# A change to a kernel

A Trainium2 kernel in raw Bass. Each change is traced through the code before it is run; then its result is given, and at the end why.

## The inputs

From the reference program:

~~~python
D_MODEL = 1024
BATCH = 1
SEQ = 256
DEPTH = 2
N_A_LAYERS = DEPTH // 2
N_B_LAYERS = DEPTH - N_A_LAYERS
RMS_EPS = 1e-6
RET_HEADS = D_MODEL // 256
RET_QK_DIM = D_MODEL // RET_HEADS
RET_V_DIM = 2 * D_MODEL // RET_HEADS
RET_IN_WIDTH = 6 * D_MODEL
RET_CHUNK = 128
RET_ROT_BASE = 10000.0
GN_EPS = 1e-6
ATT_HEADS = 16
ATT_HEAD_DIM = D_MODEL // ATT_HEADS
DIL_GROUPS = ((128, 1), (512, 4), (2048, 16))
N_GROUPS = 3
ATT_BLOCK = 128
ROPE_THETA = 500000.0
ROPE_DIMS = ATT_HEAD_DIM // 4
Q_WIDTH = N_GROUPS * ATT_HEADS * ATT_HEAD_DIM
D_FF = 2816
CONV_WIDTH = 3
MEM_LEN = 256
EPS = 1e-6
GLA_HEADS = 4
GLA_DV = 96
GLA_DK = 48
GLA_QK = GLA_HEADS * GLA_DK
GLA_WIDTH = GLA_HEADS * GLA_DV
GLA_GATE_RANK = 16
GLA_TAU = 16.0
GLA_CHUNK = 64
CONV_WIDTH_2 = 256
CONV_K = 3
MLA_HEADS = 6
MLA_NOPE = 64
MLA_ROPE = 32
MLA_V = 64
MLA_Q_RANK = 256
MLA_KV_RANK = 256
MLA_WIDTH = MLA_HEADS * MLA_V
ROPE_BASE = 10000.0
Q_BLOCK = 128
D_MIX = GLA_WIDTH + CONV_WIDTH_2 + MLA_WIDTH
def setup_inputs(seed=0):
    out = dict(first_inputs(seed))
    for name, value in second_inputs(seed + 1).items():
        if name != "x":
            out[name + "_2"] = value
    return out
def setup_inputs(seed=0):
    import zlib
    import numpy as np
    out = dict(_drawn_inputs(seed))
    spreads = {}
    factors = {'kv_norm': 3.264,
     'norm_ffn_post': 2.89,
     'ffn_conv_b': 2.833,
     'norm_mix_2': 4.492,
     'gla_b_gate_2': 44.078,
     'gla_norm_2': 64.0,
     'mla_q_norm_2': 8.0,
     'mla_kv_norm_2': 8.0,
     'norm_xattn_2': 29.041,
     'norm_mem_2': 27.652,
     'norm_final_2': 7.945}
    for name, (base, spread) in spreads.items():
        noise = np.random.default_rng([zlib.crc32(name.encode()), seed]).standard_normal(out[name].shape)
        drawn = base * np.exp(spread * noise) if base else spread * noise
        out[name] = __import__('jax').numpy.asarray(drawn.astype(out[name].dtype))
    for name, factor in factors.items():
        out[name] = (out[name] * factor).astype(out[name].dtype)
    return out
~~~

## The kernel

This version passes the check below. Parts that the changes do not touch are left out, as marked.

~~~python
from contextlib import ExitStack
import numpy as np
import concourse.bass as bass
from concourse import mybir
ALU = mybir.AluOpType
ACT = mybir.ActivationFunctionType
F32 = mybir.dt.float32
F32R = mybir.dt.float32r
I32 = mybir.dt.int32
AX_X = mybir.AxisListType.X
P = 128
SEQ = 256
NT = SEQ // P
D = 1024
KD = D // P
# ... lines 16 to 18 left out
ATT_HEADS, ATT_HD, GROUPS = 16, 64, ((128, 1), (512, 4), (2048, 16))
NG = len(GROUPS)
ROPE_DIMS = ATT_HD // 4
PAIRS = ATT_HEADS // 2
PLACES = ((0, 0), (0, 1), (1, 1), (0, 2), (1, 2), (1, 0))
CLASSES = 2 * NT
CLS = SEQ // CLASSES
assert all(d == 1 or d % CLASSES == 0 for w, d in GROUPS)
DIL_W = SEQ + 2 * CLS
V_PLACES = tuple((h, g) for g in range(NG) for h in range(2))
PW = 2 * NG * ATT_HD
ITEMS = 2 * NG
D_FF = 2816
# ... lines 32 to 35 left out
GLA_H, GLA_DK, GLA_DV, GLA_C, GLA_RANK, GLA_TAU = 4, 48, 96, 64, 16, 16.0
GQK, GV = GLA_H * GLA_DK, GLA_H * GLA_DV
NCHUNK = SEQ // GLA_C
GLA_HALF, GLA_PAIRS = P // 2, GLA_H // 2
CONV = 256
MLA_H, NOPE, MROPE, MV = 6, 64, 32, 64
# ... lines 42 to 44 left out
RANK = 256
# ... lines 46 to 52 left out
CW = 2048
RAW = 3
RING = 3
# ... lines 56 to 58 left out
def weight_blocks():
    r = np.arange
    blocks = []
# ... lines 62 to 66 left out
    def ffn(layer):
        for i in range(FF_TILES):
            cols = np.concatenate([r(P) + i * P + half * D_FF for half in range(2)])
            blocks.append(("block", "ffn_w_up", layer, cols, r(KD)))
            if i % 2 and i > 1:
                blocks.append(("out", "ffn_w_down", layer, r(D), r(2) + i - 3))
        blocks.append(("out", "ffn_w_down", layer, r(D), r(2) + 2 * (UPS - 1)))
    ffn(0)
# ... lines 75 to 84 stand in the diff
    pairs = lambda p, q: np.concatenate([r(P) + CUT[s] + u * P for u in range(2) for s in (p, q)])
    mem = r(MEM_H * MEM_HD)
    for l in range(DEPTH):
        blocks.append(("block", "mem_wk_2", l, mem, r(KD)))
        for cols in (part(9, 10), part(0, 1, 3), part(2)):
# ... lines 90 to 92 left out
        for cols in (part(11, 12), part(4), pairs(5, 7), pairs(6, 8)):
# ... lines 94 to 101 left out
    chunks, starts, at = [], [], 0
    for kind, name, layer, cols, ks in weight_blocks():
        step = 2 if kind == "out" else KD if len(cols) * KD == CW else 4
# ... lines 105 to 118 left out
def shape_tables():
# ... lines 120 to 122 left out
    ident = np.eye(P, dtype=f)
# ... lines 124 to 127 left out
    ang = (n.astype(f)[None, :] * inv[:, None]).astype(f).astype(np.float64)
    cos, sin = np.cos(ang).astype(f), np.sin(ang).astype(f)
    ret = np.concatenate(decay + [cos, sin], axis=1)
    classes = [[n[2 * t + c::CLASSES] for c in range(2)] for t in range(NT)]
    place = np.concatenate([keys for halves in classes for keys in halves])
    def mask(g, queries, keys):
        window, dil = GROUPS[g]
        dist = queries[:, None] - keys[None, :]
        return np.where((dist >= 0) & (dist % dil == 0) & (dist <= window), f(0), f(NEG)).astype(f)
    masks = []
    for qt in range(NT):
        masks.append(mask(0, place[qt * P:(qt + 1) * P], place))
        masks.append(np.concatenate([np.concatenate([mask(g, own, own) for g in ((1, 2), (2, 1))[c]], axis=1)
# ... lines 141 to 150 stand in the diff
    after = (same & (tok[:, None] > tok[None, :])).astype(f)
    inv = (f(1.0) / (f(10000.0) ** (np.arange(0, MROPE, 2, dtype=f) / f(MROPE)))).astype(f)
    sec = np.concatenate(causal + [upto, after, np.broadcast_to(inv, (P, MROPE // 2))], axis=1)
    return ident, np.ascontiguousarray(ret), np.ascontiguousarray(dil), np.ascontiguousarray(sec)
def hybrid_stack(nc, x_in, x_cols_in, wstream, cols_d, rows_in, gate_in, mem_in, mem_cols_in, pos_in, ident_d, ret_in, dil_in, sec_in, out):
    chunks, starts, _ = chunk_plan()
# ... lines 157 to 159 left out
    with ctx:
        def sb(name, shape, dt=F32):
            return ctx.enter_context(nc.sbuf_tensor(name, shape, dt))
        def sem(name):
            return ctx.enter_context(nc.semaphore(name))
        raw = sb("raw", [P, RAW, CW])
        whi = sb("whi", [P, RING, CW], F32R)
        wlo = sb("wlo", [P, RING, CW], F32R)
        x = sb("x", [P, NT, D])
# ... lines 169 to 176 stand in the diff
        tables = sb("tables", [P, 2048])
        wgate = sb("wgate", [GLA_RANK + 1, DEPTH * GQK])
# ... lines 179 to 182 left out
        rstd_row = sb("rstd_row", [P, SEQ])
        arena = sb("arena", [P, 13344])
        sq_sum, rstd, var_eps, half = stat[:, 0:8], stat[:, 8:16], stat[:, 16:24], stat[:, 24:32]
# ... lines 186 to 192 left out
        ones = stat[:, 70:71]
        x_sq, x_rstd, ph_rstd = stat[:, 78:80], stat[:, 80:82], stat[:, 82:84]
# ... lines 195 to 199 left out
        pair = ctx.enter_context(nc.psum_tensor("pair", [P, 2, 2, 512], F32))
        bank = ctx.enter_context(nc.psum_tensor("bank", [P, 4, 512], F32))
        acc = bank[:, :, :].rearrange("p (t n) c -> p t (n c)", t=NT)
        def cut(at, *shape):
            n = int(np.prod(shape))
            v = arena[:, at:at + n]
            if len(shape) == 2:
                v = v.rearrange("p (a b) -> p a b", a=shape[0])
            elif len(shape) == 3:
                v = v.rearrange("p (a b c) -> p a b c", a=shape[0], b=shape[1])
            return v
# ... lines 211 to 224 left out
        f_gelu = [cut(512 + i * SEQ, SEQ) for i in range(2)]
        f_gv = [cut(1024 + i * SEQ, SEQ) for i in range(2)]
# ... lines 227 to 244 stand in the diff
        c_b, c_g = c_bg[:, :, 0:SEQ], c_bg[:, :, SEQ:2 * SEQ]
        c_c, c_u, c_o = (cut(7776 + i * 512, 2, SEQ) for i in range(3))
# ... lines 247 to 264 left out
        upto, after = tables[:, 384:512], tables[:, 512:640]
        inv_freq = tables[:, 640:656]
        rstd_sq = tables[:, 700:956]
        ang, turns, tmp16 = (tables[:, 700 + i * 32:732 + i * 32].rearrange("p (t f) -> p t f", t=NT) for i in range(3))
# ... lines 269 to 288 left out
        tables_in = sem("tables_in")
# ... lines 290 to 293 left out
        hi_ready, lo_ready, chunk_used = sem("hi_ready"), sem("lo_ready"), sem("chunk_used")
        half_used = sem("half_used")
        drained_a = [sem(f"drained_by_act{i}") for i in range(2)]
        drained_v = [sem(f"drained_by_dve{i}") for i in range(2)]
# ... lines 298 to 304 stand in the diff
        x_ready, post_ready = sem("x_ready"), sem("post_ready")
        dve_step, act_step = sem("dve_step"), sem("act_step")
# ... lines 307 to 309 left out
        cross_out, conv_done, gelu_done = sem("cross_out"), sem("conv_done"), sem("gelu_done")
# ... lines 311 to 313 left out
        roped, qk_turned, qk_out = sem("roped"), sem("qk_turned"), sem("qk_out")
        max_ready, exp_done, p_turned = sem("max_ready"), sem("exp_done"), sem("p_turned")
        pt_act, pt_dve = sem("pt_by_act"), sem("pt_by_dve")
# ... lines 317 to 319 left out
        p_weighed, pair_mixed = sem("p_weighed"), sem("pair_mixed")
# ... lines 321 to 326 left out
        q_hi, q_lo = sem("q_hi"), sem("q_lo")
        o_split = sem("o_split")
# ... lines 329 to 336 left out
            def up(self, what, k=1):
                self.n[what] = self.n.get(what, 0) + k
                return self.n[what]
            def at(self, what):
                return self.n.get(what, 0)
            def next_block(self, reader):
                p = self.block % 2
                before = dict(self.by[p])
                self.block += 1
                self.by[p][reader] += 1
                return p, self.by[p][reader], before
# ... lines 348 to 354 left out
        LAST = ATT_HEADS - 1
        def dil_banks(n):
            b = 2 if n == LAST else 0
            return bank[:, b:b + 2, :].rearrange("p a b -> p (a b)")
        def in_place(rows):
            return rows.rearrange("p (r j) -> p r j", r=CLASSES)
        def by_class(rows):
            return rows.rearrange("p (j r) -> p r j", r=CLASSES)
# ... lines 363 to 370 left out
        block = ctx.enter_context(nc.Block())
# ... lines 372 to 416 left out
        def _(pool):
# ... lines 418 to 462 left out
            def group_rsqrt():
                pool.wait_ge(var_ready, w.up("var"))
                pool.tensor_tensor(var_eps[:, 0:NT], sq_sum[:, 0:NT], ffn_eps, ALU.add).then_inc(rstd_step, 1)
# ... lines 466 to 470 left out
            post_rsqrt()
            pool.wait_ge(x_ready, w.up("x", NT))
# ... lines 473 to 479 stand in the diff
            load_gain(2)
            x_rsqrt()
# ... lines 482 to 486 left out
            pool.dma_start(tables[:, 0:656], sec_in).then_inc(tables_in, 16)
# ... lines 488 to 533 left out
        def _(pe):
# ... lines 535 to 539 left out
            def begin_block(reader):
                p, _, before = w.next_block(reader)
                if before["a"]:
                    pe.wait_ge(drained_a[p], before["a"])
                if before["v"]:
                    pe.wait_ge(drained_v[p], before["v"])
# ... lines 546 to 573 stand in the diff
                wd = len(cs)
                first, last = (0, wd) if part is None else (part * wd // 2, (part + 1) * wd // 2)
                left = (KD if len(ks) == 4 else len(ks))
                k = 0
                between = list(between)
# ... lines 579 to 598 left out
            def features(reader, hi, lo, k0=0, lhs_ready=None, between=()):
                p = begin_block(reader)
                between = list(between)
                for k in range(0, KD, 4):
# ... lines 603 to 606 left out
                    for s in range(4):
# ... lines 608 to 624 left out
                        for f in range(4):
                            sl = slice(s * 512 + f * P, s * 512 + (f + 1) * P)
# ... lines 627 to 630 left out
                        if s == 3:
                            mm.then_inc(chunk_used, 1)
# ... lines 633 to 639 stand in the diff
                pe.wait_ge(lo_ready, c + 1)
                slot = c % RING
                if held is not None:
                    order = [("low", k) for k in range(3)] + [i for k in range(KD - 3) for i in (("high", k), ("low", k + 3))] + [("high", k) for k in range(KD - 3, KD)]
                    for step, k in order:
                        (high_row if step == "low" else low_row)(k)
# ... lines 646 to 654 stand in the diff
                    mm.then_inc(chunk_used, 1)
                    w.chunk += 1
                    return
                if merged:
# ... lines 659 to 668 stand in the diff
                        else:
                            mm = product(pair[:, p, f, 0:SEQ], whi[:, slot, sl], wlo[:, slot, sl], ahi[:, k, :], alo[:, k, :], k == 0, k == KD - 1)
                    if k == KD - 1:
                        mm.then_inc(chunk_used, 1)
# ... lines 673 to 675 left out
            def to_model(hi, lo, tiles, first, last, into=None, between=(), tile_ready=None, second_free=None):
                between = list(between)
# ... lines 678 to 789 left out
            def spread_rows():
                pe.wait_ge(x_rstd_ready, w.up("x_rstd", NT))
                for t in range(NT):
                    mm = pe.matmul(bank[:, 0, t * P:(t + 1) * P], x_rstd[:, t:t + 1].to_broadcast([P, P]), ident[:, :], start=True, stop=True)
# ... lines 794 to 801 stand in the diff
                        for part in range(NT):
                            rows = slice(c * CLS + part * CLS // NT, c * CLS + (part + 1) * CLS // NT)
                            mm = pe.matmul(bank[rows, 0, t:t + 1], of_class[:, :, 2 * t + c], x_rstd[:, part:part + 1], start=True, stop=True,
                                           tile_position=(0, rows.start))
                mm.then_inc(rstd_spread, 1)
# ... lines 807 to 862 left out
            def ffn(l):
# ... lines 864 to 866 left out
                for j in range(UPS + 1):
# ... lines 868 to 872 left out
                    if j:
                        i = j - 1
                        to_model(bhi, blo, (2 * (i % 4), 2 * (i % 4) + 1), i == 0, i == UPS - 1,
# ... lines 876 to 903 stand in the diff
                            g = 0 if part == 0 else ((1, 2), (2, 1))[c][part - 1]
                            i = PLACES.index((h, g))
                            rows = slice((i % 2) * ATT_HD, (i % 2 + 1) * ATT_HD)
# ... lines 907 to 915 stand in the diff
                n = 2 * b + h
                pe.wait_ge(p_weighed, 2 * (n + 1))
                for qt in range(NT):
                    for s in range(0, DIL_W, P):
                        mm = pe.transpose(dil_banks(n)[:, qt * 512 + s:qt * 512 + s + P], d_p[n % 2][:, qt * DIL_W + s:qt * DIL_W + s + P], ident[:, :])
                mm.then_inc(p_turned, 1)
            def dil_mix(b):
                pe.wait_ge(pt_act, 2 * (b + 1))
                pe.wait_ge(pt_dve, 2 * (b + 1))
                pe.wait_ge(drained_a[d_vpair[b][0]], d_vpair[b][1])
                if b and b < PAIRS - 1:
                    pe.wait_ge(o_split, b)
                v = d_v[b % 2]
                out_t = [mixed_bank(b)[h * ATT_HD:(h + 1) * ATT_HD, :] for h in range(2)]
                pt = [d_pt[h].rearrange("p (q c) -> p q c", q=NT) for h in range(2)]
                for kt in range(NT):
                    for h in range(2):
                        pe.matmul(out_t[h].rearrange("p (q c) -> p q c", q=NT), v[:, kt, h * ATT_HD:(h + 1) * ATT_HD],
                                  pt[h][:, :, kt * P:(kt + 1) * P], start=kt == 0, stop=False, skip_group_check=True)
                for qt in range(NT):
                    for c in range(2):
                        for h in range(2):
                            item = slice(P + c * P + h * ATT_HD, P + c * P + (h + 1) * ATT_HD)
                            own = slice(qt * P + c * CLS, qt * P + (c + 1) * CLS)
                            mm = pe.matmul(out_t[h][:, own], v[:, qt, item], pt[h][:, qt, SEQ + c * CLS:SEQ + (c + 1) * CLS], start=False,
                                           stop=(qt, c) == (NT - 1, 1), skip_group_check=True)
                mm.then_inc(pair_mixed, 1)
            aside = next_pair()
            keep_warm(aside, 18)
            pe.wait_ge(post_ready, 2 + 4)
            held = []
# ... lines 947 to 980 stand in the diff
                         second_free=None if i else second_free)
            def dil_out(i, t, nb, ending=None):
                slot = (w.chunk + i // 2) % RING
                sl = slice(i % 2 * D + nb * 512, i % 2 * D + (nb + 1) * 512)
# ... lines 985 to 1015 left out
            for l in range(DEPTH):
# ... lines 1017 to 1101 left out
                    if t == NT - 1:
                        mm.then_inc(gla_pe, 1)
# ... lines 1104 to 1110 stand in the diff
                    mm.then_inc(qk_turned, 1)
                def mla_scores(h):
# ... lines 1113 to 1116 left out
                    pe.wait_ge(qk_out, 3 * PAIRS + l * MLA_H + h + 1)
# ... lines 1118 to 1264 left out
        def _(act):
# ... lines 1266 to 1285 left out
            def used(k):
                for _ in range(k):
                    split_hi(w.chunk)
                    w.chunk += 1
                act.wait_ge(chunk_used, w.chunk)
            def passed():
                w.chunk += 1
                act.wait_ge(chunk_used, w.chunk)
            def catch_up():
                split_hi(w.chunk - 1)
# ... lines 1296 to 1330 left out
            def read_block(dst, cs=None, func=ACT.Copy, scale=None):
                p, n, _ = w.next_block("a")
                wd = 512 if cs is None else cs
                if scale is None:
                    ins = act.activation(dst, pair[:, p, :, 0:wd], func)
                else:
                    for t in range(NT):
                        ins = act.activation(dst[:, t, :], pair[:, p, t, 0:wd], func, scale=scale[:, t:t + 1])
                ins.then_inc(drained_a[p], 1)
# ... lines 1340 to 1451 left out
            for k in range(KD):
                if k % 2 == 0:
                    act.wait_ge(turned_lo, w.at("turn") - KD // 2 + k // 2 + 1)
                ins = act.activation(in_place(ahi[:, k, :]), by_class(bank[:, k // 2, (k % 2) * SEQ:(k % 2 + 1) * SEQ]), ACT.Copy,
                               scale=cols[:, COLS["norm_mix_pre"] + KD + k:COLS["norm_mix_pre"] + KD + k + 1])
# ... lines 1457 to 1466 stand in the diff
                shift, total = (last_nmx, last_den) if n == LAST else (nmx, den)
                for qt, sl in enumerate((slice(0, DIL_W), slice(DIL_W, 2 * DIL_W))):
                    act.activation(d_p[n % 2][:, sl], d_p[n % 2][:, sl], ACT.Exp, bias=shift[:, qt:qt + 1],
                                   scale=ATT_HD ** -0.5, accum_out=total[:, qt:qt + 1]).then_inc(exp_done, 1)
            def dil_pt(b, h):
                n = 2 * b + h
                act.wait_ge(p_turned, n + 1)
                act.activation(d_pt[n % 2][:, 0:DIL_W], dil_banks(n)[:, 0:DIL_W], ACT.Copy).then_inc(pt_act, 1)
            def read_values(v):
                p, n, _ = w.next_block("a")
                low, high = slice(0, CLS), slice(CLS, P)
                for t in range(NT):
                    act.activation(v[low, t, 0:2 * P], pair[low, p, t, 0:2 * P], ACT.Copy, scale=ph_rstd[low, t:t + 1]).then_inc(act_step, 1)
                    act.activation(v[high, t, :].rearrange("p (a d) -> p a d", a=3)[:, 0:3:2, :],
                                   pair[high, p, t, 0:2 * P].rearrange("p (a d) -> p a d", a=2), ACT.Copy,
                                   scale=ph_rstd[high, t:t + 1]).then_inc(act_step, 1)
# ... lines 1483 to 1524 stand in the diff
            w.chunk += 1
            dil_pt(c, 1)
# ... lines 1527 to 1535 left out
            for l in range(DEPTH):
# ... lines 1537 to 1616 left out
                ins.then_inc(drained_a[p], 1)
# ... lines 1618 to 1620 left out
                def mla(g):
                    if 0 <= g - 3 < MLA_H:
                        h = g - 3
# ... lines 1624 to 1630 stand in the diff
                        act.wait_ge(max_ready, mla_at(l) + h + 1)
                        for qt, sl in enumerate((slice(0, P), slice(P, 384))):
                            act.activation(m_p[h % 2][:, sl], m_p[h % 2][:, sl], ACT.Exp, bias=nmx[:, qt:qt + 1],
                                           scale=MQK ** -0.5, accum_out=den[:, qt:qt + 1]).then_inc(exp_done, 1)
                    if g >= 5 and g % 2:
                        a = (g - 5) // 2
                        act.wait_ge(mixed, RET_HEADS + l * (MLA_H + MEM_H) + 2 * (a + 1))
# ... lines 1638 to 1753 left out
        def _(dve):
# ... lines 1755 to 1763 left out
            def used(k):
                for _ in range(k):
                    split_lo(w.chunk)
                    w.chunk += 1
                dve.wait_ge(chunk_used, w.chunk)
            def passed():
                w.chunk += 1
                dve.wait_ge(chunk_used, w.chunk)
            def catch_up():
                split_lo(w.chunk - 1)
            def step(ins):
                ins.then_inc(dve_step, 1)
                dve.wait_ge(dve_step, w.up("step"))
# ... lines 1777 to 1969 left out
            def ffn(l):
# ... lines 1971 to 1976 left out
                for i in range(FF_TILES):
# ... lines 1978 to 2007 left out
                    if l and i == 2 * MEM_AT + 1:
# ... lines 2009 to 2011 left out
                        dve.wait_ge(drained_v[p], n)
                        dve.tensor_copy(warm_v, half[:, 0:1]).then_inc(mem_row_ready, 1)
# ... lines 2014 to 2016 left out
                        gv_low(i)
                    if i % 2 and i > 1:
# ... lines 2019 to 2040 stand in the diff
                dve.wait_ge(scored, RET_HEADS + n + 1)
                if n and own is None:
# ... lines 2043 to 2053 left out
            def dil_max(b, h):
                n = 2 * b + h
                in_blocks = lambda rows: rows.rearrange("p (q a c) -> p q a c", q=NT, c=P)
                softmax_max(by_rows(dil_banks(n)), in_blocks(d_mask), in_blocks(d_p[n % 2]), ((False, 0, 0, 0), (False, 1, 1, 1)),
                            ATT_HD ** -0.5, n, n - 1 if n >= 2 else 0, (last_mx, last_nmx) if n == LAST else None)
            def dil_pt(b, h):
                n = 2 * b + h
                dve.wait_ge(p_turned, n + 1)
                if n >= 2:
                    dve.wait_ge(pair_mixed, b)
                dve.tensor_copy(d_pt[n % 2][:, DIL_W:2 * DIL_W], dil_banks(n)[:, 512:512 + DIL_W]).then_inc(pt_dve, 1)
            def dil_weigh(b, h):
                n = 2 * b + h
                dve.wait_ge(exp_done, 2 * (n + 1))
                if n:
                    dve.wait_ge(p_weighed, 2 * n)
                step(dve.reciprocal(rden, last_den if n == LAST else den))
                for t in range(NT):
                    sl = slice(t * DIL_W, (t + 1) * DIL_W)
                    dve.tensor_scalar(d_p[n % 2][:, sl], d_p[n % 2][:, sl], rden[:, t:t + 1], None, ALU.mult).then_inc(p_weighed, 1)
            dve.wait_ge(tables_in, 16)
            def dil_osplit(b):
                dve.wait_ge(pair_mixed, b + 1)
                src = in_place(mixed_bank(b))
                dve.tensor_copy(by_class(bhi[:, KD + b, :]), src).then_inc(dve_step, 1)
                dve.wait_ge(dve_step, w.up("step"))
# ... lines 2080 to 2120 stand in the diff
            dil_pt(c, 1)
            split_lo(w.chunk - 2)
            dil_osplit(c)
# ... lines 2124 to 2376 left out
            dve.scalar_tensor_tensor(xn[:, 0, first], x[:, 0, first], x_rstd[:, 0:1], gain_row[:, first], ALU.mult, ALU.mult).then_inc(dve_step, 1)
            dve.wait_ge(x_ssq, NT * (4 + 2 * DEPTH) + 3)
            dve.tensor_scalar(var_eps[:, 0:1], sq_sum[:, 0:1], sq_sum[:, 1:2], EPS, ALU.add, ALU.add).then_inc(rstd_step, 1)
            dve.scalar_tensor_tensor(xn[:, 0, second], x[:, 0, second], x_rstd[:, 0:1], gain_row[:, second], ALU.mult, ALU.mult).then_inc(x_ready, 1)
            dve.wait_ge(x_rstd_ready, NT * (4 + 2 * DEPTH) + 2)
            dve.scalar_tensor_tensor(xn[:, 1, second], x[:, 1, second], x_rstd[:, 1:2], gain_row[:, second], ALU.mult, ALU.mult).then_inc(x_ready, 1)
def kernel(**inputs):
# ... lines 2384 to 2389 stand in the diff
        m = a[name] if layer is None else a[name][layer]
        m = m.reshape(-1, P, m.shape[1])[ks][:, :, cs].transpose(1, 0, 2)
# ... lines 2392 to 2397 left out
    cols = np.concatenate([tile(a["norm_mix_pre"]), tile(a["kv_norm"]), tile(a["norm_ffn_pre"]), tile(a["ret_gn_gain"]),
                           tile(a["norm_mix_2"]), tile(a["norm_xattn_2"]), tile(a["norm_mem_2"]), tile(gla),
                           tile(a["mla_q_norm_2"]), tile(a["mla_kv_norm_2"]), ff, cw], axis=1)
    post, ffp = a["norm_mix_post"], a["norm_ffn_post"]
    rows = np.stack([post[0], ffp[0], post[1], ffp[1], a["norm_final_2"]])
    gate = np.concatenate([a["gla_w_gate_2"], a["gla_b_gate_2"][:, None, :]], axis=1).transpose(1, 0, 2).reshape(GLA_RANK + 1, -1)
    ident, ret, dil, sec = shape_tables()
# ... lines 2405 to 2411 left out
    args = [nc.dram_tensor(k, v.shape, mybir.dt.from_np(v.dtype), kind="ExternalInput").ap() for k, v in arrays.items()]
    args.append(nc.dram_tensor("out_d", (SEQ, D), F32, kind="ExternalOutput").ap())
# ... lines 2414 to 2416 left out
~~~

## The check

Each version is built for the chip and then run in the instruction-level simulator with its race detector on. The run must end, and the outputs must be finite and agree with the reference within bounds. A version can fail by a data race, a semaphore race, a deadlock, NaN or inf, wrong values, a read of memory that it has not written, or a refusal by the build. The simulator fills memory that was never written with NaN and refuses most reads of bytes that still belong to an earlier tile.

## Change 1, to the kernel above

~~~diff
--- before.py
+++ after.py
@@ -75,10 +75,10 @@
     gw = ATT_HEADS * ATT_HD
     for b in range(PAIRS):
         at = lambda places: np.concatenate([r(ATT_HD) + g * gw + (2 * b + h) * ATT_HD for h, g in places])
-        cols = at(PLACES)
-        blocks.append(("block", "att_w_kv", None, cols, r(KD)))
-        blocks.append(("block", "att_w_kv", None, at(V_PLACES) + NG * gw, r(KD)))
-        blocks.append(("block", "att_w_q", 0, cols, r(KD)))
+        tiles = np.concatenate([at(PLACES), at(PLACES) + 2 * NG * gw]).reshape(ITEMS // 2, 2 * P)
+        ups = [("block", "att_w", None, cols, r(KD)) for cols in tiles]
+        values = [("block", "att_w", None, at(V_PLACES) + NG * gw, r(KD))]
+        blocks += ups[:1] + values + ups[1:] if b == 0 else ups + values
     blocks.append(("out", "att_w_o", 0, r(D), r(KD)))
     ffn(1)
     part = lambda *ps: np.concatenate([r(CUT[p], CUT[p + 1]) for p in ps])
@@ -141,10 +141,11 @@
                                      for c, own in enumerate(classes[qt])], axis=0))
     inv = (f(500000.0) ** (-np.arange(0, ROPE_DIMS, 2, dtype=f) / f(ROPE_DIMS))).astype(f)
     ang = (n.astype(f)[:, None] * inv[None, :]).astype(f).astype(np.float64)
-    def by_token(t):
-        t = np.concatenate([t, t], axis=1).astype(f)[place].reshape(NT, P, 1, ROPE_DIMS)
-        return np.broadcast_to(t, (NT, P, ITEMS, ROPE_DIMS)).transpose(1, 0, 2, 3).reshape(P, -1)
-    dil = np.concatenate(masks + [by_token(np.cos(ang)), by_token(np.sin(ang))], axis=1)
+    turn, sway = np.ones((ATT_HD, SEQ), f), np.zeros((ATT_HD, SEQ), f)
+    turn[0:ROPE_DIMS] = np.tile(np.cos(ang).astype(f)[place].T, (2, 1))
+    sway[0:ROPE_DIMS // 2] = -np.sin(ang).astype(f)[place].T
+    sway[ROPE_DIMS // 2:ROPE_DIMS] = np.sin(ang).astype(f)[place].T
+    dil = np.concatenate(masks + [np.tile(turn, (2, 1)), np.tile(sway, (2, 1))], axis=1)
     causal = [np.where((tok[:, None] + qt * P) >= np.arange((qt + 1) * P)[None, :], f(0), f(NEG)).astype(f) for qt in range(NT)]
     same = (tok[:, None] // GLA_C) == (tok[None, :] // GLA_C)
     upto = (same & (tok[:, None] <= tok[None, :])).astype(f)
@@ -169,8 +170,8 @@
         xn = sb("xn", [P, NT, D])
         ahl = sb("ahl", [P, KD, 2, SEQ], F32R)
         ahi, alo = ahl[:, :, 0, :], ahl[:, :, 1, :]
-        bhi = sb("bhi", [P, 2 * KD, SEQ], F32R)
-        blo = sb("blo", [P, 2 * KD, SEQ], F32R)
+        bhl = sb("bhl", [P, 2 * KD, 2, SEQ], F32R)
+        bhi, blo = bhl[:, :, 0, :], bhl[:, :, 1, :]
         ident = sb("ident", [P, P])
         cols = sb("cols", [P, NCOLS])
         gain_row = sb("gain_row", [P, D])
@@ -227,18 +228,16 @@
         f_cross = [cut(1536 + i * 512, 2, SEQ) for i in range(2)]
         f_u = [cut(2560 + i * 512, 2, SEQ) for i in range(2)]
         f_gate = [cut(3584 + i * SEQ, SEQ) for i in range(2)]
-        d_k = cut(0, NT, PW)
-        d_q = cut(768, NT, PW)
+        d_cross = [cut(i * 512, 2, SEQ) for i in range(2)]
+        d_u, d_sway = cut(1024, 2, SEQ), cut(6144, 2, SEQ)
         d_v = [cut(1536 + i * 768, NT, PW) for i in range(2)]
-        d_t = cut(3072, ITEMS, SEQ)
+        d_t = [cut(at, ITEMS, SEQ) for at in (3072, 8448)]
         d_p = [cut(4608 + i * NT * DIL_W, NT * DIL_W) for i in range(2)]
         d_pt = [cut(6912 + i * NT * DIL_W, NT * DIL_W) for i in range(2)]
-        d_rc = cut(9216, NT * ITEMS, ROPE_DIMS)
-        d_rs = cut(9408, NT * ITEMS, ROPE_DIMS)
-        DIL_ROPE = NT * ITEMS * ROPE_DIMS
         d_mask = tables[:, 0:NT * DIL_W]
-        dcos = tables[:, NT * DIL_W:NT * DIL_W + DIL_ROPE].rearrange("p (a b) -> p a b", b=ROPE_DIMS)
-        dsin = tables[:, NT * DIL_W + DIL_ROPE:NT * DIL_W + 2 * DIL_ROPE].rearrange("p (a b) -> p a b", b=ROPE_DIMS)
+        d_rope = tables[:, NT * DIL_W:NT * DIL_W + 2 * SEQ].rearrange("p (a s) -> p a s", a=2)
+        each_tile = lambda rows: rows.unsqueeze(1).to_broadcast([P, 2, SEQ])
+        ROPE_SWAP = [*range(ROPE_DIMS // 2, ROPE_DIMS), *range(ROPE_DIMS // 2), *range(ROPE_DIMS, 32)]
         m_sgg, m_sgm, m_kr = cut(0, NT, GV), cut(768, NT, MLA_W), cut(1536, NT, MROPE)
         m_gqk, m_gv = cut(1600, NT, 400), cut(2400, NT, GV)
         c_bg = cut(1600, 2, 2 * SEQ)
@@ -298,7 +297,7 @@
         turned, turned_hi, turned_lo = sem("turned"), sem("turned_hi"), sem("turned_lo")
         ssq_ready, var_ready, rstd_ready = sem("ssq_ready"), sem("var_ready"), sem("rstd_ready")
         x_ssq, x_rstd_ready = sem("x_ssq"), sem("x_rstd_ready")
-        rstd_spread, spread_out = sem("rstd_spread"), sem("spread_out")
+        rstd_spread, spread_out, phases_out = sem("rstd_spread"), sem("spread_out"), sem("phases_out")
         x_half, gv_ready = sem("x_half"), sem("gv_ready")
         row_hi, row_lo = sem("row_hi"), sem("row_lo")
         rstd_step = sem("rstd_step")
@@ -473,7 +472,7 @@
             load_gain(1)
             raw_rsqrt(D * EPS)
             pool.wait_ge(masked, 2 * RET_HEADS)
-            pool.dma_start(tables[:, 0:NT * DIL_W + 2 * DIL_ROPE], dil_in).then_inc(tables_in, 16)
+            pool.dma_start(tables[:, 0:NT * DIL_W + 2 * SEQ], dil_in).then_inc(tables_in, 16)
             scale_gates(0, 1, FF_TILES - 1)
             post_rsqrt(raw_eps)
             pool.wait_ge(x_ready, w.up("x", NT))
@@ -546,28 +545,6 @@
                 return p
             def in_order(rows, t):
                 return rows[:, t * P:(t + 1) * P]
-            def first_tokens(reader, last_turned, tile=in_order):
-                p = begin_block(reader)
-                wd = len(chunks[w.chunk][2])
-                for half in range(2):
-                    c = w.chunk
-                    pe.wait_ge(lo_ready, c + 1)
-                    slot = c % RING
-                    for step, s in (("high", 0), ("high", 1), ("low", 0), ("high", 2), ("low", 1), ("high", 3), ("low", 2), ("low", 3)):
-                        k = 4 * half + s
-                        (high_row if step == "high" else low_row)(k)
-                        sl = slice(s * wd, (s + 1) * wd)
-                        for t in range(NT):
-                            o = pair[:, p, t, 0:wd]
-                            if step == "high":
-                                pe.matmul(o, tile(bhi[:, k, :], t), whi[:, slot, sl], start=k == 0, stop=False, skip_group_check=True)
-                                pe.matmul(o, tile(bhi[:, k, :], t), wlo[:, slot, sl], start=False, stop=False, skip_group_check=True)
-                            else:
-                                mm = pe.matmul(o, tile(blo[:, k, :], t), whi[:, slot, sl], start=False, stop=k == KD - 1, skip_group_check=True)
-                        if step == "high" and k == 1:
-                            last_turned()
-                    mm.then_inc(chunk_used, 1)
-                    w.chunk += 1
             def tokens(reader, hi, lo, k0=0, lhs_ready=None, between=(), tile=in_order, part=None):
                 p = begin_block(reader)
                 name, layer, cs, ks = chunks[w.chunk]
@@ -633,7 +610,7 @@
                         if s % 2 and between:
                             between.pop(0)()
                     w.chunk += 1
-            def up_tile(held=None, between=(), merged=True):
+            def up_tile(held=None, between=(), merged=True, acts=(ahl, ahl)):
                 p = begin_block("v")
                 between = list(between)
                 c = w.chunk
@@ -646,9 +623,9 @@
                         for f in range(2):
                             sl = slice((2 * k + f) * P, (2 * k + f + 1) * P)
                             if step == "low":
-                                mm = pe.matmul(pair[:, p, f, SEQ:2 * SEQ], wlo[:, slot, sl], ahi[:, k, :], start=k == 0, stop=False, skip_group_check=True)
+                                mm = pe.matmul(pair[:, p, f, SEQ:2 * SEQ], wlo[:, slot, sl], acts[f][:, k, 0, :], start=k == 0, stop=False, skip_group_check=True)
                             else:
-                                both = ahl[:, k, :, :].rearrange("p c s -> p (c s)")
+                                both = acts[f][:, k, :, :].rearrange("p c s -> p (c s)")
                                 mm = pe.matmul(pair[:, p, f, :], whi[:, slot, sl], both, start=False, stop=k == KD - 1, skip_group_check=True)
                         if (step, k) == ("low", 1):
                             held()
@@ -659,10 +636,10 @@
                     for k in range(KD):
                         for f in range(2):
                             sl = slice((2 * k + f) * P, (2 * k + f + 1) * P)
-                            pe.matmul(pair[:, p, f, SEQ:2 * SEQ], wlo[:, slot, sl], ahi[:, k, :], start=k == 0, stop=False, skip_group_check=True)
+                            pe.matmul(pair[:, p, f, SEQ:2 * SEQ], wlo[:, slot, sl], acts[f][:, k, 0, :], start=k == 0, stop=False, skip_group_check=True)
                 for k in range(KD):
-                    both = ahl[:, k, :, :].rearrange("p c s -> p (c s)")
                     for f in range(2):
+                        both = acts[f][:, k, :, :].rearrange("p c s -> p (c s)")
                         sl = slice((2 * k + f) * P, (2 * k + f + 1) * P)
                         if merged:
                             mm = pe.matmul(pair[:, p, f, :], whi[:, slot, sl], both, start=False, stop=k == KD - 1, skip_group_check=True)
@@ -794,8 +771,10 @@
                 mm.then_inc(rstd_spread, 1)
                 w.up("spread")
             def spread_phases():
-                pe.wait_ge(q_lo, 2)
+                pe.wait_ge(q_lo, 4)
                 pe.wait_ge(x_rstd_ready, w.up("x_rstd", NT))
+                for t in range(NT):
+                    pe.matmul(bank[:, 1, t * P:(t + 1) * P], x_rstd[:, t:t + 1].to_broadcast([P, P]), ident[:, :], start=True, stop=True)
                 of_class = ident[:, :].rearrange("p (j r) -> p j r", r=CLASSES)
                 for t in range(NT):
                     for c in range(2):
@@ -876,28 +855,20 @@
                                  tile_ready=lambda s: pe.wait_ge(gv_lo, base + 2 * i + s + 1))
                 w.up("gv", FF_TILES)
             ffn(0)
-            def dil_turn(b):
-                pe.wait_ge(roped, 4 * (b + 1))
-                if b:
-                    pe.wait_ge(pt_act, 2 * b)
-                    pe.wait_ge(pt_dve, 2 * b)
-                for r in range(3):
-                    for i in range(2):
-                        src, tile = (d_k, 2 * r + i) if 2 * r + i < 3 else (d_q, 2 * r + i - 3)
-                        for t in range(NT):
-                            mm = pe.transpose(bank[:, r, (i * NT + t) * P:(i * NT + t + 1) * P],
-                                              src[:, t, tile * P:(tile + 1) * P], ident[:, :])
-                    mm.then_inc(qk_turned, 1)
             def dil_scores(b, h):
                 n = 2 * b + h
-                flat = dil_banks(n)
+                flat, keys_queries = dil_banks(n), d_t[b % 2]
                 if h == 0:
                     pe.wait_ge(qk_out, 3 * (b + 1))
-                elif n < LAST:
+                if n == LAST:
+                    pe.wait_ge(o_split, b)
+                elif n:
                     pe.wait_ge(pt_act, n)
                     pe.wait_ge(pt_dve, n)
                 else:
-                    pe.wait_ge(o_split, b)
+                    pe.wait_ge(q_lo, KD)
+                    pe.wait_ge(spread_out, w.at("spread"))
+                    pe.wait_ge(phases_out, 1)
                 for qt in range(NT):
                     for part in range(3):
                         for c in range(2):
@@ -907,9 +878,9 @@
                             own = slice(qt * P + c * CLS, qt * P + (c + 1) * CLS)
                             scores = by_rows(flat)[c * CLS:(c + 1) * CLS, qt]
                             if g == 0:
-                                pe.matmul(scores[:, 0:2, :], d_t[rows, 3 + i // 2, own], d_t[rows, i // 2, :], start=True, stop=True)
+                                pe.matmul(scores[:, 0:2, :], keys_queries[rows, 3 + i // 2, own], keys_queries[rows, i // 2, :], start=True, stop=True)
                             else:
-                                mm = pe.matmul(scores[:, 2, (part - 1) * CLS:part * CLS], d_t[rows, 3 + i // 2, own], d_t[rows, i // 2, own],
+                                mm = pe.matmul(scores[:, 2, (part - 1) * CLS:part * CLS], keys_queries[rows, 3 + i // 2, own], keys_queries[rows, i // 2, own],
                                                start=True, stop=True)
                 mm.then_inc(scored, 1)
             def dil_pturn(b, h):
@@ -947,34 +918,25 @@
             turn_rows(added, (0, 2, 0), aside, held)
             d_vpair = {}
             for b in range(PAIRS):
-                at = {i: nothing for i in range(12)}
+                def step(does, h, c=b - 1):
+                    return (lambda: does(c) if h is None else does(c, h)) if b else nothing
                 if b == 0:
-                    at[5] = spread_phases
+                    up_tile(held[0], acts=(bhl, bhl))
+                    tokens("a", bhi, blo, between=[nothing, nothing, nothing, spread_phases])
+                    pe.wait_ge(q_lo, KD)
+                else:
+                    up_tile(acts=(bhl, bhl), between=[nothing, nothing, nothing, step(dil_scores, 0)])
+                value_block = w.block - 1
+                up_tile(acts=(bhl, ahl))
+                up_tile(acts=(ahl, ahl), between=[step(dil_pturn, 0), nothing, nothing, step(dil_scores, 1)])
                 if b:
-                    c = b - 1
-                    at[2] = lambda c=c: dil_turn(c)
-                    at[4] = lambda c=c: dil_scores(c, 0)
-                    at[7] = lambda c=c: dil_pturn(c, 0)
-                    at[9] = lambda c=c: dil_scores(c, 1)
-                if b >= 2:
-                    at[0] = lambda c=b - 2: dil_pturn(c, 1)
-                    at[2] = lambda c=b - 2: (dil_mix(c), dil_turn(c + 1))
-                steps = [at[i] for i in range(12)]
-                if b == 0:
-                    first_tokens("a", held[0])
-                else:
-                    tokens("a", bhi, blo, between=steps[0:4])
-                tokens("a", bhi, blo, between=steps[4:8])
-                p = (w.block - 1) % 2
-                d_vpair[b] = (p, w.by[p]["a"])
-                if b == 0:
-                    pe.wait_ge(q_lo, KD)
-                tokens("a", ahi, alo, between=steps[8:12])
+                    tokens("a", bhi, blo, between=[nothing, nothing, step(dil_pturn, 1), step(dil_mix, None)])
+                    value_block = w.block - 1
+                d_vpair[b] = (value_block % 2, w.by[value_block % 2]["a"])
             c = PAIRS - 1
             second_free = []
             into = summed_in_pairs(second_free)
-            steps = [lambda: dil_pturn(c - 1, 1), lambda: (dil_mix(c - 1), dil_turn(c)), lambda: (dil_scores(c, 0), dil_scores(c, 1)),
-                     nothing]
+            steps = [lambda: dil_scores(c, 0), lambda: dil_scores(c, 1), nothing, nothing]
             for i in range(2):
                 pe.wait_ge(o_split, 2 * (i + 1))
                 to_model(bhi, blo, (KD + 2 * i, KD + 2 * i + 1), i == 0, False, into, steps[2 * i:2 * i + 2],
@@ -1104,7 +1066,7 @@
                 def mla_turn(h):
                     if h == 0:
                         pe.wait_ge(gla_dve, gd + 7)
-                        pe.wait_ge(roped, 4 * PAIRS + 4 * (l + 1))
+                        pe.wait_ge(roped, 4 * (l + 1))
                     for s, src in enumerate((m_q, m_k)):
                         for t in range(NT):
                             mm = pe.transpose(bank[0:MQK, 0, (s * NT + t) * P:(s * NT + t + 1) * P], src[:, t, h, :], ident[:, :])
@@ -1457,10 +1419,9 @@
                 if k % 2:
                     ins.then_inc(q_hi, 1)
             row_squares(added)
-            def qk_copy(b):
-                for r in range(3):
-                    act.wait_ge(qk_turned, 3 * b + r + 1)
-                    act.activation(d_t[:, 2 * r:2 * r + 2, :], bank[:, r, :], ACT.Copy).then_inc(qk_out, 1)
+            def dil_cross():
+                p, n, _ = w.next_block("v")
+                act.activation(d_cross[p], pair[:, p, :, SEQ:2 * SEQ], ACT.Copy).then_inc(cross_out, 1)
             def dil_exp(b, h):
                 n = 2 * b + h
                 act.wait_ge(max_ready, n + 1)
@@ -1483,42 +1444,44 @@
                     act.activation(v[high, t, P:2 * P], pair[low, p, t, 2 * P:3 * P], ACT.Copy, scale=ph_rstd[low, t:t + 1]).then_inc(act_step, 1)
                     ins = act.activation(v[low, t, 2 * P:3 * P], pair[high, p, t, 2 * P:3 * P], ACT.Copy, scale=ph_rstd[high, t:t + 1])
                     ins.then_inc(drained_a[p] if t == NT - 1 else act_step, 1)
+            def phases():
+                act.wait_ge(rstd_spread, w.up("spread"))
+                act.activation(ph_rstd, bank[:, 0, 0:NT], ACT.Copy).then_inc(phases_out, 1)
+                act.activation(in_place(rstd_row[:, :]), by_class(bank[:, 1, 0:SEQ]), ACT.Copy).then_inc(spread_out, 1)
+                act.wait_ge(phases_out, 1)
             for b in range(PAIRS):
                 c = b - 1
-                if b >= 2:
-                    dil_pt(b - 2, 1)
-                used(1)
-                if b:
-                    qk_copy(c)
-                used(1)
+                passed()
+                dil_cross()
+                catch_up()
                 if b == 0:
                     used(1)
-                    act.wait_ge(rstd_spread, w.up("spread"))
-                    act.activation(ph_rstd, bank[:, 0, 0:NT], ACT.Copy).then_inc(spread_out, 1)
-                    act.wait_ge(spread_out, w.at("spread"))
-                read_block(d_k, PW, scale=ph_rstd)
-                if b:
+                    passed()
+                    phases()
+                    read_values(d_v[0])
+                    catch_up()
+                else:
                     dil_exp(c, 0)
-                if b:
-                    used(1)
-                passed()
+                passed()
+                dil_cross()
+                catch_up()
                 if b:
                     dil_pt(c, 0)
-                catch_up()
-                if b >= 2:
-                    act.wait_ge(pair_mixed, b - 1)
-                read_values(d_v[b % 2])
-                used(1)
+                passed()
+                dil_cross()
+                catch_up()
                 if b:
                     dil_exp(c, 1)
-                passed()
-                read_block(d_q, PW, scale=ph_rstd)
-                catch_up()
+                    used(1)
+                    dil_pt(c, 1)
+                    passed()
+                    catch_up()
+                    if b >= 2:
+                        act.wait_ge(pair_mixed, b - 1)
+                    read_values(d_v[b % 2])
             c = PAIRS - 1
-            dil_pt(c - 1, 1)
-            qk_copy(c)
+            dil_exp(c, 0)
             used(1)
-            dil_exp(c, 0)
             dil_exp(c, 1)
             used(1)
             dil_pt(c, 0)
@@ -1624,7 +1587,7 @@
                         act.wait_ge(p_turned, mla_at(l) + h + 1)
                         act.activation(m_pt[h % 2], bank[:, 2, 0:384], ACT.Copy).then_inc(pt_act, 1)
                     if g < MLA_H:
-                        act.wait_ge(qk_turned, 3 * PAIRS + l * MLA_H + g + 1)
+                        act.wait_ge(qk_turned, l * MLA_H + g + 1)
                         act.activation(m_t[g % 2][0:MQK, :], bank[0:MQK, 0, :], ACT.Copy).then_inc(qk_out, 1)
                     if 0 <= g - 1 < MLA_H:
                         h = g - 1
@@ -2019,22 +1982,27 @@
                         used(1)
                 add_post()
             ffn(0)
-            w.up("spread")
             rows_out([(bhi, blo, 0)], [COLS["kv_norm"]], True, True)
             catch_up()
             for k in range(KD):
                 dve.wait_ge(q_hi, k // 2 + 1)
                 low_half(alo[:, k, :], bank[:, k // 2, (k % 2) * SEQ:(k % 2 + 1) * SEQ], ahi[:, k, :],
                          COLS["norm_mix_pre"] + KD + k, True).then_inc(q_lo, 1)
-            def rope(buf, p, n):
-                v = buf.rearrange("p t (i d) -> p (t i) d", d=ATT_HD)
-                dve.wait_ge(drained_a[p], n)
-                dve.tensor_tensor(d_rc, v[:, :, 0:ROPE_DIMS], dcos, ALU.mult).then_inc(dve_step, 1)
-                dve.tensor_tensor(d_rs, v[:, :, 0:ROPE_DIMS], dsin, ALU.mult).then_inc(dve_step, 1)
-                dve.wait_ge(dve_step, w.up("step", 2))
-                h = ROPE_DIMS // 2
-                dve.tensor_tensor(v[:, :, 0:h], d_rc[:, :, 0:h], d_rs[:, :, h:2 * h], ALU.subtract).then_inc(roped, 1)
-                dve.tensor_tensor(v[:, :, h:2 * h], d_rc[:, :, h:2 * h], d_rs[:, :, 0:h], ALU.add).then_inc(roped, 1)
+            drawn = []
+            def dil_sum():
+                p, n, _ = w.next_block("v")
+                dve.wait_ge(cross_out, w.up("cross"))
+                dve.tensor_tensor(d_u, pair[:, p, :, 0:SEQ], d_cross[p], ALU.add).then_inc(drained_v[p], 1)
+                drawn[:] = [drained_v[p], n]
+            def dil_rope(b, j):
+                tiles = d_t[b % 2][:, 2 * j:2 * j + 2, :]
+                dve.wait_ge(*drawn)
+                dve.stream_shuffle(d_sway, d_u, ROPE_SWAP).then_inc(dve_step, 1)
+                dve.tensor_tensor(tiles, d_u, each_tile(d_rope[:, 0, :]), ALU.mult).then_inc(dve_step, 1)
+                dve.wait_ge(dve_step, w.up("step", 2) - 1)
+                dve.tensor_tensor(d_sway, d_sway, each_tile(d_rope[:, 1, :]), ALU.mult).then_inc(dve_step, 1)
+                dve.wait_ge(dve_step, w.up("step"))
+                dve.tensor_tensor(tiles, tiles, d_sway, ALU.add).then_inc(qk_out, 1)
             top, top_neg = mx, nmx
             def softmax_max(src, mask, dst, parts, scale, n, prior, own=None):
                 mx, nmx = own or (top, top_neg)
@@ -2080,41 +2048,49 @@
                 dve.tensor_tensor(by_class(blo[:, KD + b, :]), src, by_class(bhi[:, KD + b, :].bitcast(F32)), ALU.subtract).then_inc(o_split, 1)
             for b in range(PAIRS):
                 c = b - 1
-                if b >= 2:
-                    dil_pt(b - 2, 1)
-                used(1)
-                used(1)
-                p, n, _ = w.next_block("a")
-                if b:
-                    dil_max(c, 0)
-                rope(d_k, p, n)
-                if b:
-                    dil_weigh(c, 0)
-                used(1)
+                passed()
                 if b >= 2:
                     dil_osplit(b - 2)
-                passed()
-                w.next_block("a")
+                dil_sum()
+                if b == 0:
+                    catch_up()
+                    used(1)
+                    passed()
+                    w.next_block("a")
+                    dve.wait_ge(spread_out, w.up("spread"))
+                    step(dve.tensor_tensor(d_rope, d_rope, each_tile(rstd_row[:, :]), ALU.mult))
+                    dil_rope(0, 0)
+                else:
+                    dil_max(c, 0)
+                    dil_rope(b, 0)
+                    dil_weigh(c, 0)
+                catch_up()
+                passed()
+                dil_sum()
+                dil_rope(b, 1)
                 if b:
                     dil_pt(c, 0)
                 catch_up()
                 passed()
+                dil_sum()
                 if b:
                     dil_max(c, 1)
-                catch_up()
-                passed()
-                p, n, _ = w.next_block("a")
+                dil_rope(b, 2)
                 if b:
                     dil_weigh(c, 1)
-                rope(d_q, p, n)
-                catch_up()
+                catch_up()
+                if b:
+                    used(1)
+                    dil_pt(c, 1)
+                    passed()
+                    w.next_block("a")
+                    catch_up()
             c = PAIRS - 1
-            dil_pt(c - 1, 1)
             dil_osplit(c - 1)
+            dil_max(c, 0)
+            dil_weigh(c, 0)
             used(1)
-            dil_max(c, 0)
             dil_max(c, 1)
-            dil_weigh(c, 0)
             dil_weigh(c, 1)
             w.chunk += 2
             dil_pt(c, 0)
@@ -2384,6 +2360,7 @@
     import concourse.bacc as bacc
     from concourse.bass_utils import run_bass_kernel_spmd as run
     a = {k: np.ascontiguousarray(v) for k, v in inputs.items()}
+    a["att_w"] = np.concatenate([a["att_w_kv"], a["att_w_q"][0]], axis=1)
     chunks, starts, total = chunk_plan()
     stream = np.empty(total, np.float32)
     for (name, layer, cs, ks), at in zip(chunks, starts):
~~~

### Trace

1. Hunks in order.
 - Weight blocks: per pair, three 256-column tiles plus one 384-column value block.
 - Tables: transposed `turn`/`sway`.
 - `bhl` joins `bhi`/`blo`.
 - Arena: `d_cross`, `d_u`, `d_sway`, two `d_t`; `d_rope` in `tables`.
 - New semaphore `phases_out`; DMA width.
 - `first_tokens` removed; `up_tile` gains `acts`.
 - `spread_phases` also writes bank 1.
 - `dil_turn` removed; `dil_scores` waits change.
 - PE pair loop and tail.
 - `roped`/`qk_turned` offsets for MLA.
 - ACT `dil_cross`, `phases`, loop.
 - DVE `dil_sum`, `dil_rope`, loop.
 - Host: `att_w`.

2. Weights. `at(PLACES)` has 6*64 = 384 columns; with queries 768, reshaped to 3 x 256. 256*8 = 2048 = CW, so each is one chunk. Values: 384*8 = 3072, so step 4, two chunks. Five chunks per pair. `att_w` joins `att_w_kv` (2*NG*gw wide) and `att_w_q[0]`, so the offset 2*NG*gw reaches the queries. Tiles are k0,k1 / k2,q0 / q1,q2. PE uses `(bhl,bhl)`, `(bhl,ahl)`, `(ahl,ahl)`: keys from b, queries from a. Matches.

3. Tables. CLS = 64, DIL_W = 384, masks 768 columns, plus 256 + 256 = 1280, equal to `NT * DIL_W + 2 * SEQ`. `tables` has 2048 columns. The DMA still follows `masked`. The columns past 1152 are newly overwritten; the retention layout is left out, so nothing is concluded from it.

4. Rotation. `ROPE_SWAP` has 32 entries, 8..15, 0..7, 16..31, applied inside each 32-partition quadrant. Items start at partitions 0 and 64, so dims 0..15 lie in quadrants 0 and 2. Quadrants 1 and 3 are also swapped, but their `sway` rows are zero. Dims 0..7 give x1 cos - x2 sin, dims 8..15 x2 cos + x1 sin. Correct values.

5. Scale by position. PE writes `x_rstd` broadcast times `ident` into bank 1, giving rstd by token. ACT copies `in_place(rstd_row)` from `by_class(bank 1)`: position r*64+j takes token 4j+r, which is `place`. DVE multiplies both halves of `d_rope` once, through `step`. Keys and queries are both scaled once. Good.

6. Does the bank 1 write race? The wait is now `q_lo` 4. `low_half` for k = 0..3 reads banks 0 and 1, and each follows its `q_hi`. Banks 0 and 1 are free then. Afterwards `dil_scores(0,0)` waits `q_lo` KD, `spread_out` and `phases_out` 1, so both ACT reads are finished. Closed.

7. Arena. `d_cross` 0..1024, `d_u` 1024..1536, `d_v` 1536..3072, `d_t[0]` 3072..4608, `d_p` 4608..6144, `d_sway` 6144..6656, `d_pt` 6912..8448, `d_t[1]` 8448..9984 of 13344. No overlap among them.

8. PSUM blocks. PE order for b=0: v, a, v, v; later v, v, v, a. ACT: cross, values, cross, cross; later three crosses, values. DVE: sum, `next_block("a")`, sum, sum; later the same as PE. `d_vpair[0]` takes `w.block - 1` just after the value block; later pairs retake it after `tokens`. Counts agree.

9. Can ACT overwrite `d_cross[p]` before DVE reads it? The next block in p starts only after `drained_v[p]`, which `dil_sum` raises after reading. ACT waits `chunk_used` for that block. The same-bank reads are ordered by `cross_out`, then the add. Closed.

10. DVE scratch. `dil_sum` writes `d_u`; `dil_rope` waits on `drawn`. Shuffle and multiply give two `dve_step` increments; the wait at total minus 1 is for the shuffle, and DVE is strict FIFO per the Trainium skill's TensorE page, so the shuffle's increment comes first. The next multiply raises one more and the wait for the full count covers `tiles` too. The last add reads `d_sway`; the next shuffle waits for a later `dil_sum`, behind that add. `d_u` is rewritten only after both its readers were waited for. Closed.

11. `d_t` reuse. DVE at b writes `d_t[b % 2]`, last read by scores of b-2. `dil_max(b-2,1)` waited on `scored` in iteration b-1. For b=7, slot 1 was read for b=5 and released in b=6. PE waits `qk_out` 3*(b+1): 3, 15 at b=4, 24 at b=7. MLA's offset 3*PAIRS stays 24. Closed.

12. Removed turns. `qk_turned` loses 24 increments and `roped` loses 32; the printed MLA waits drop exactly those. The drained_a wait for values stays in `dil_mix`.

13. Deadlock, b=0, first chunk n. DVE's earlier `catch_up` makes n+2, the one after up 1 makes n+3, `used` makes n+4. PE runs up, two value chunks, up. ACT phases need rstd rows that `row_squares` already started. No cycle.

14. Deadlock, b=4, c=3. PE: up 1, scores 6; its waits are `pt_act`/`pt_dve` 6 from iteration 3 and `qk_out` 12. DVE sums, maxes, rotates, weighs, then splits the first value chunk. Up 2 needs an earlier split. `p_turned` 7 comes in up 3, whose chunk was split in iteration 3. Scores 7 wait `pt` 7. `dil_mix(3)` waits `o_split` 3, from `dil_osplit(2)` early in iteration 4, and the values read in iteration 3. ACT's `pair_mixed` b-1 = 3 comes from iteration 3. All resolve.

15. Tail. Scores 14 wait `pt` 14, raised in iteration 7. Scores 15 use banks 2 and 3 and wait `o_split` 7; `dil_osplit(6)` precedes `dil_max(7,0)`. Out chunks m+1 and m+2 are split before the loop ends; DVE's `used(1)` and ACT's two give the later ones as before. Closes.

16. Does the new `d_cross` traffic upset `cross_out` in `ffn(1)`? DVE uses `w.up("cross")`, a running count; ffn's lines are left out, so no fault is shown. DVE's `w.up("spread")` moved from before `rows_out` to its wait, still one per spread.

17. Operands: `dil_sum` has one PSUM input; the shuffle and multiplies are SBUF only and all start at partition 0; `bhi` now has the strided form `ahi` already had. The riskiest access is the reused `d_u`/`d_sway` pair, closed by `dve.wait_ge(*drawn)` and the full-count `dve_step` wait. No printed line leads to a failure, so a pass is forecast, with residual risk in left-out counters.

Verdict before the run: it passes the check (chance of passing: 80 in 100).

### Result

The version passed the check. It also gave the right result on a Trainium2 chip.

## Why change 1 passed

A near version deadlocked:

~~~text
DeadlockException: Deadlock detected!
simulate(): machine quiescent with 9 timeline(s) still parked — deadlock:
  Core 0: DVE waits for ACT, ACT waits for PE, PE waits for DVE.
  The program has branches, so an instruction said to be still to come may never run.
  Core 0: DVE is stuck at I-11121 (TensorTensor, kernel.py:2062): spread_out (Sem146) is 2 and must be >= 3. ACT I-9535 (Activation, kernel.py:1306) would add 1, but comes 230 instructions after I-9189, where ACT is stuck; 2 more instructions would add to it.
[cut]
~~~

From that version to this one:

~~~diff
--- before.py
+++ after.py
@@ -1983,5 +1983,4 @@
                 add_post()
             ffn(0)
-            w.up("spread")
             rows_out([(bhi, blo, 0)], [COLS["kv_norm"]], True, True)
             catch_up()
~~~

The delicate place is the private count that DVE keeps for `spread_out`. In the old kernel DVE did not wait for the spread made by `spread_phases`, so a bare `w.up("spread")` before `rows_out` counted it. Now DVE itself needs that spread, to scale `d_rope` by `rstd_row`, and waits with `dve.wait_ge(spread_out, w.up("spread"))`. The bump has moved into that wait, and the diff deletes the bare line.

The near version kept both. Its wait therefore asked for one more increment than ACT had given: the message reads "spread_out (Sem146) is 2 and must be >= 3" at a DVE TensorTensor, likely the `d_rope` multiply directly after the wait. ACT's next increment lies 230 instructions beyond where ACT is stuck. ACT waits for PE, and PE for DVE; the printed part of the message does not name those two semaphores, but PE's waits on `lo_ready`, which DVE's `split_lo` would raise, or on blocks DVE drains fit.

With the bare line gone the wait asks for 2, the second of which `phases` supplies through its `rstd_row` copy and `.then_inc(spread_out, 1)`.

The rule comes from the code and the message: when a wait uses a running count, the count must have advanced exactly once per increment of its semaphore, up to the one waited for. The passing run on the chip agrees.

The trace in hindsight. The forecast was right. Step 16 decided it: the `w.up("spread")` "moved from before `rows_out` to its wait, still one per spread" is the very line that the near version got wrong. It gave no numbers; the message supplies them, 2 reached and 3 demanded. Step 17 named the `d_u`/`d_sway` pair as riskiest; those waits do hold.

Steps 13 to 15 rest on how far ahead `split_lo` works, which is left out, so their split counts ("n+2", "m+1 and m+2") were guesses; step 16 left the `cross` count in `ffn(1)` open and step 3 the old table layout. The passing runs show no deadlock or wrong result from these.

To carry over. When an engine starts waiting on a semaphore whose increments it used to skip with a bare count bump, check that the bump moved into the wait and that the value demanded equals the increments given by then.
